# A change to a kernel

A Trainium2 kernel in Tile. Each change is traced through the code before it is run; then its result is given, and at the end why.

## The inputs

From the reference program:

~~~python
D_MODEL = 1024
BATCH = 1
SEQ = 512
DEPTH = 1
EPS = 1e-5
SSD_EXPAND = 2
D_SSD = SSD_EXPAND * D_MODEL
SSD_HEAD_DIM = 64
SSD_HEADS = D_SSD // SSD_HEAD_DIM
SSD_GROUPS = 4
SSD_STATE = 128
SSD_CONV = 4
SSD_CHUNK = 128
D_CONV_IN = D_SSD + 2 * SSD_GROUPS * SSD_STATE
POOL_WINDOWS = (2, 4, 8, 16)
N_POOL_GROUPS = len(POOL_WINDOWS)
D_POOL = D_MODEL
POOL_GROUP_DIM = D_POOL // N_POOL_GROUPS
N_BRANCHES = 2
IN_SPLITS = (D_SSD, D_CONV_IN, SSD_HEADS, D_POOL, N_BRANCHES * D_MODEL)
D_IN_PROJ = sum(IN_SPLITS)
N_EXPERTS = 32
TOP_K = 4
D_EXPERT = D_MODEL
SWIGLU_LIMIT = 7.0
SWIGLU_ALPHA = 1.702
MOE_BLOCK = 128
kernel_name = 'hybrid_ssd_pool_moe_adaln_block'
_first_inputs = setup_inputs
~~~

The reference program's inputs, by name, type and shape:

~~~text
x: float32 [1, 512, 1024]
c: float32 [1, 1024]
w_ada: float32 [1, 1024, 6144]
b_ada: float32 [1, 6144]
norm_mix_w: float32 [1, 1024]
w_in: float32 [1, 1024, 8224]
conv_w: float32 [1, 4, 3072]
conv_b: float32 [1, 3072]
dt_bias: float32 [1, 32]
a_log: float32 [1, 32]
d_skip: float32 [1, 32]
ssd_norm_w: float32 [1, 2048]
w_ssd_out: float32 [1, 2048, 1024]
w_pool: float32 [1, 4, 256, 256]
pool_scale: float32 [1, 1024]
w_pool_out: float32 [1, 1024, 1024]
w_out: float32 [1, 1024, 1024]
norm_ffn_w: float32 [1, 1024]
w_router: float32 [1, 1024, 32]
b_router: float32 [1, 32]
w_gu: float32 [1, 32, 1024, 2048]
b_gu: float32 [1, 32, 2048]
w_down: float32 [1, 32, 1024, 1024]
b_down: float32 [1, 32, 1024]
norm_final_w: float32 [1024]
~~~

## The kernel

This version passes the check below. Parts that the changes do not touch are left out, as marked.

~~~python
from contextlib import ExitStack
import numpy as np
import concourse.bass as bass
import concourse.tile as tile
from concourse import mybir
from concourse._compat import with_exitstack
F32 = mybir.dt.float32
F32R = mybir.dt.float32r
BF16 = mybir.dt.bfloat16
I32 = mybir.dt.int32
U32 = mybir.dt.uint32
AF = mybir.ActivationFunctionType
ALU = mybir.AluOpType
AX = mybir.AxisListType
PSUM = bass.MemoryType.PSUM
DRAM = bass.MemoryType.DRAM
P = 128
D = 1024
T = 512
NB = 4
KD = 8
NH = 32
NE = 32
EPS = 1e-5
LIM = 7.0
ALPHA = 1.702
C_ID, C_TRI, C_IOTA, C_RC, C_P, C_P5, C_B, C_PM, C_NP = 0, 128, 256, 385, 449, 450, 451, 455, 457
C_KR, C_KC, C_BD, C_CAP, C_H = 458, 490, 491, 495, 527
C_N = 528
C_STRI, C_E = 528, 656
C_ALL = 688
Q_CW, Q_CB, Q_SN, Q_PS, Q_NM, Q_C, Q_NF, Q_DS = 0, 96, 120, 136, 144, 152, 160, 168
Q_N = 184
R_AL, R_DB, R_BR = 0, 32, 64
R_N = 96
FIXED, SMALL = 1, 15
def room(r):
    return 192 if r == NE - 1 else 64 if FIXED <= r < FIXED + SMALL else P
def order_of_ranks():
    s, f = iter(range(FIXED, FIXED + SMALL)), iter(range(FIXED + SMALL, NE - 1))
    kinds = [s, s] + [f, s] * 5 + [None, s] + [f, s] * 5 + [f] * 5 + [s, s]
    return list(range(FIXED)) + [next(k) if k else NE - 1 for k in kinds]
@with_exitstack
def hybrid_block(ctx: ExitStack, tc: tile.TileContext, cst, cols, rows, xt, xf, wad0, wada, bada,
# ... lines 45 to 47 left out
    V, S, G, TE, SP = nc.vector, nc.scalar, nc.gpsimd, nc.tensor, nc.sync
    sb = ctx.enter_context(tc.tile_pool(name="sb", bufs=1))
    pm = ctx.enter_context(tc.tile_pool(name="pm", bufs=4, space=PSUM))
    dr = ctx.enter_context(tc.tile_pool(name="dr", bufs=1, space=DRAM))
    uid = [0]
    def T_(tag, cols_, dt=F32, parts=P):
        uid[0] += 1
        return sb.tile([parts, cols_], dt, tag=tag, name=f"{tag}_{uid[0]}")
    def bank(tag="mm"):
        uid[0] += 1
        return pm.tile([P, 512], F32, tag=tag, name=f"{tag}_{uid[0]}")
    class Halves:
        def __init__(self, tag):
            self.t, self.i = T_(tag, 1024), -1
        def __call__(self):
            self.i += 1
            o = self.i % 2 * 512
            return self.t[:, o:o + 512]
    class Rot:
        def __init__(self, tags):
            self.tags, self.i = tags, -1
        def __call__(self, cols_=512, dt=F32, parts=P):
            self.i += 1
            return T_(self.tags[self.i % len(self.tags)], cols_, dt, parts)
    def stt(out_, in0, s, in1, op0, op1):
        V.scalar_tensor_tensor(out_, in0, s, in1, op0, op1)
    def tt(out_, in0, in1, op):
        V.tensor_tensor(out_, in0, in1, op=op)
    def split(hi, lo, src):
        S.activation(hi, src, AF.Copy)
        V.tensor_tensor(lo, src, hi.bitcast(F32), op=ALU.subtract)
# ... lines 79 to 104 left out
    def load(src, tag=None, n=2048):
        r = T_(tag, n) if tag else raw(n)
        SP.dma_start(r, src)
        return r
    wh_rot, wl_rot = Rot(["wh0", "wh1"]), Rot(["wl0", "wl1"])
    def load_split(src, m=2048, r=None):
        r = r or load(src, n=m)
        hi, lo = wh_rot(m, F32R), wl_rot(m, F32R)
        for i in range(0, m, 1024):
            split(hi[:, i:i + 1024], lo[:, i:i + 1024], r[:, i:i + 1024])
        return hi, lo
# ... lines 116 to 124 left out
    ada_w.append([load(wad0[1, i], t) for i, t in enumerate(("r3", "r4"))])
    us.append(load(wu[1]))
    ada_w[1] += [load(wad0[1, i + 2], t) for i, t in enumerate(("S4", "S5"))]
    def xk(k):
        return xT[k // 4][:, (k % 4) * 512:(k % 4 + 1) * 512]
# ... lines 130 to 133 left out
    E = T_("E", 32, F32R)
# ... lines 135 to 140 left out
    y_d = dr.tile([T + P, D], F32, name="y_d")
    def ada_bias(ps, groups):
        for j, g in enumerate(groups):
            TE.matmul(ps[j * 32:(j + 1) * 32, :], E[0:64, g:g + 1].bitcast(F32).to_broadcast([64, 32]), b12.bitcast(F32),
                      start=True, stop=False)
    def rows_to_cols(row, n=4):
        pc = bank("ss")
        for i in range(4):
            TE.transpose(pc[:, i * 32 * n:(i + 1) * 32 * n], row[0:32 * n, i * P:(i + 1) * P], ident[0:32 * n, 0:32 * n])
        return pc[:, 0:P * n].rearrange("p (i j x) -> p j i x", i=4, j=n)[:, :, :, 0]
    def by4(t):
        return t.rearrange("p (j i) -> p j i", i=4)
# ... lines 153 to 161 left out
    S.activation(rstd, ssq, AF.Sqrt, bias=eps1, scale=1.0 / D)
# ... lines 163 to 167 left out
    def hh(k):
        return hhT[k // 4][:, (k % 4) * 512:(k % 4 + 1) * 512]
    def hl(k):
        return hlT[k // 4][:, (k % 4) * 512:(k % 4 + 1) * 512]
# ... lines 172 to 185 left out
    def make_h0(hf, sc):
        for k in range(4 * hf, 4 * hf + 4):
            sh_, sc_ = sc[:, k % 4:k % 4 + 1], sc[:, 4 + k % 4:5 + k % 4]
            if k % 2:
                S.activation(xk(k), xk(k), AF.Identity, scale=sc_, bias=sh_)
            else:
                V.tensor_scalar(xk(k), xk(k), sc_, sh_, op0=ALU.mult, op1=ALU.add)
            split(hh(k), hl(k), xk(k))
    def proj(ps, wh, wl, ks=range(KD)):
        for k in ks:
            a, b = wh[:, k * P:(k + 1) * P], wl[:, k * P:(k + 1) * P]
            TE.matmul(ps, a, hh(k), start=k == 0, stop=False)
            TE.matmul(ps, a, hl(k), start=False, stop=False)
            TE.matmul(ps, b, hh(k), start=False, stop=k == KD - 1)
# ... lines 200 to 202 left out
    wu2.append(load_split(None, r=us[1]))
    first = [[(bank("mm"), whi[:, i:i + 1024], wlo[:, i:i + 1024]) for i in (0, 1024)] for whi, wlo in wu2]
    def first_products(pair, ks):
        for k in ks:
            for f in first[pair]:
                proj(*f, [k])
# ... lines 209 to 216 left out
    GV = T_("GV", NB * NE * 3, BF16)
# ... lines 218 to 224 left out
    def early():
        zt = T_("q15", 512)
        V.memset(zt, 0.0)
        for n in range(2):
            G.dma_start(y_d[T:T + P, n * 512:(n + 1) * 512], zt)
        SP.dma_start(wrt, wr)
        br = raw(1536)
        for r in range(4):
            SP.dma_start(br[r * 32:(r + 1) * 32, :], ball[:, (r // 2) * 1536:(r // 2 + 1) * 1536])
        S.activation(bt, br, AF.Copy)
        for r in (32, 96):
            V.tensor_tensor(bt[r:r + 32, :], br[r:r + 32, :], bt[r:r + 32, :].bitcast(F32), op=ALU.subtract)
    def v3(ap):
        return ap.rearrange("p (c h) -> p c h", c=NB)
    def rowb(o):
        return rw[:, o:o + NH].unsqueeze(1).to_broadcast([P, NB, NH])
    dt, negA, a2 = T_("dt", P), T_("negA", NH), T_("a2", 2 * P)
    ac, dte, eac, cdk = T_("ac", P), T_("dte", P), T_("eac", P), T_("cdk", P)
    AH = T_("AH", 512, F32R, parts=64)
    def make_dt():
        w = load(wdt, n=256)
        ps = bank("mm")
# ... lines 247 to 259 left out
        S.activation(da, da, AF.Exp, scale=-1.0)
        V.tensor_scalar(dq, da, 2.0, None, op0=ALU.add)
# ... lines 262 to 287 left out
    mod_d = dr.tile([8, 512], F32, name="mod_d")
    colf = T_("colf", 16)
    lb = T_("lb", NE)
    accs = []
    def other_ada(r, tag):
        acc = T_(tag, 512)
        for hf in range(2):
            w = load(wada[r, hf])
            for k in range(4):
                kk = hf * 4 + k
                wk = w[:, k * 512:(k + 1) * 512]
                if kk == 0:
                    V.tensor_scalar(acc, wk, ca[:, 0:1], None, op0=ALU.mult)
                else:
                    stt(acc, wk, ca[:, kk:kk + 1], acc, ALU.mult, ALU.add)
        accs.append(acc)
    def ada_rows(r0, scales):
        n = len(scales)
        ps = bank("mm")
# ... lines 307 to 317 left out
    def router_weights():
        pl_ = bank("ss")
        for k in range(KD):
            TE.matmul(pl_[:, 0:NE], colf[:, k:k + 1].to_broadcast([P, P]), wrt[:, k * NE:(k + 1) * NE], start=k == 0, stop=k == KD - 1)
        tt(lb, pl_[:, 0:NE], rw[:, R_BR:R_BR + NE], ALU.add)
        stt(colf[:, 8:16], colf[:, 8:16], 1.0, qc[:, Q_NF:Q_NF + 8], ALU.add, ALU.mult)
        tt(wrt.rearrange("p (k e) -> p k e", k=KD), wrt.rearrange("p (k e) -> p k e", k=KD),
           colf[:, 8:16].unsqueeze(2).to_broadcast([P, KD, NE]), ALU.mult)
    yp_d = dr.tile([KD, P, 512], F32, name="yp_d")
    ys_d = dr.tile([KD, P, 512], F32, name="ys_d")
# ... lines 328 to 330 left out
    def ph(k):
        return p2h[k // 4][:, (k % 4) * 512:(k % 4 + 1) * 512]
    def pl(k):
        return p2l[k // 4][:, (k % 4) * 512:(k % 4 + 1) * 512]
    u_rot, s_rot = Rot(["q4", "q5"]), Rot(["q6", "q7", "q8"])
    pph, ppl = Rot(["q9", "q10", "q11", "q12"]), Rot(["q13", "q14", "q15", "q16"])
    def pooled(ps, gi):
# ... lines 338 to 346 left out
        m = s_rot()
        stt(m[:, win:512], s[:, win:512], 1.0 / win, u[:, win:512], ALU.mult, ALU.subtract)
        tt(m[:, 0:win], s[:, 0:win], cs[:, C_RC + gi * 16:C_RC + gi * 16 + win], ALU.mult)
        tt(m[:, 0:win], m[:, 0:win], u[:, 0:win], ALU.subtract)
        hi, lo = pph(512, F32R), ppl(512, F32R)
        split(hi, lo, m)
        return hi, lo
    def pool_out(gi, pp):
        for o in range(2):
# ... lines 356 to 363 left out
            pc = qc[:, Q_PS + f:Q_PS + f + 1]
            S.activation(ph(f), ps, AF.Copy, scale=pc)
            stt(pl(f), ps, pc, ph(f).bitcast(F32), ALU.mult, ALU.subtract)
    before = None
    for gi in range(4):
        if gi < 2:
            pss = [f[0] for f in first[gi]]
        else:
            whi, wlo = load_split(wu[gi])
            pss = [bank("mm") for i in range(2)]
            for i in range(2):
                proj(pss[i], whi[:, i * 1024:(i + 1) * 1024], wlo[:, i * 1024:(i + 1) * 1024])
        if gi == 1:
            wplh, wpll = T_("r3", 2048, F32R), T_("r4", 2048, F32R)
            split(wplh, wpll, load(wpl))
        if before:
            pool_out(*before)
        before = gi, [pooled(ps, gi) for ps in pss]
    make_dt()
    pool_out(*before)
    for jj in range(4):
        whi, wlo = load_split(wpo[jj])
        for i in range(2):
# ... lines 387 to 394 left out
            st = st_rot()
            S.activation(st, ps, AF.Copy)
            SP.dma_start(yp_d[j], st)
        other_ada(jj, ("q9", "q10", "q13", "q14")[jj])
    V.tensor_copy(by4(colf[:, 0:8]), rows_to_cols(ada_rows(0, [0.5, 0.5, 1.0, 1.0]))[:, 2:4])
    th_rot, eac_rot = Rot(["q7"]), Rot(["q4", "q5"])
    dec_rot, xw_rot, H_rot = Rot(["q8", "q9", "q10"]), Rot(["q13", "q14"]), Rot(["q11", "q12", "q15"])
    def conv(ps, j, acc):
        S.activation(acc, ps, AF.Identity, scale=cwh[:, j * 4 + 3:j * 4 + 4], bias=cwh[:, Q_CB + j:Q_CB + j + 1])
        for s in (1, 2, 3):
            stt(acc[:, s:512], ps[:, 0:512 - s], cwh[:, j * 4 + 3 - s:j * 4 + 4 - s], acc[:, s:512], ALU.mult, ALU.add)
        t = th_rot()
        S.activation(t, acc, AF.Tanh)
        stt(acc, t, 1.0, acc, ALU.add, ALU.mult)
    def c3(ap):
        return ap.rearrange("p (c l) -> p c l", c=NB)
    def hb(src, g8, n, c=None):
        v = v3(src)
        if c is None:
            return v[:, :, g8:g8 + n].unsqueeze(3).to_broadcast([P, NB, n, 64])
        return v[:, c, g8:g8 + n].unsqueeze(2).to_broadcast([P, n, 64])
    def h4(ap):
        return ap.rearrange("p c (h q) -> p c h q", q=64)
    def h3(ap):
        return ap.rearrange("p (h q) -> p h q", q=64)
    bcs, xys, zs = {}, {}, {}
    def proj_bc(g):
# ... lines 422 to 429 left out
        for c in range(NB):
            TE.transpose(pb[:, c * P:(c + 1) * P], Bf[:, c * P:(c + 1) * P], ident)
        S.activation(Bt, pb, AF.Copy)
        pcb = bank("ss")
        for c in range(NB):
            TE.matmul(pcb[:, c * P:(c + 1) * P], Bf[:, c * P:(c + 1) * P], Cf[:, c * P:(c + 1) * P], start=True, stop=True)
        tt(c3(CB), c3(pcb), tri.unsqueeze(1).to_broadcast([P, NB, P]), ALU.mult)
        bcs[g] = (Cf, Bt, CB)
    def proj_xs(g):
        Xd, y = T_("S4", 2048), T_("S5", 2048)
        for ii in range(2):
            whi, wlo = load_split(wx[g * 3 + 1 + ii])
            for i2 in range(2):
# ... lines 443 to 448 left out
                for c in range(NB):
                    TE.transpose(px[:, c * P:(c + 1) * P], xs[:, c * P:(c + 1) * P], ident)
                fs = slice(i * P, (i + 1) * P)
                hs = 8 * g + 2 * i
                tt(h4(c3(Xd)[:, :, fs]), h4(c3(px)), hb(dt, hs, 2), ALU.mult)
        xys[g] = (Xd, y)
    def proj_z(g):
        z = T_(("S6", "r4")[g % 2], 2048)
        for ii in range(2):
            whi, wlo = load_split(wz[g * 2 + ii])
            for i2 in range(2):
                ps = bank("mm")
                proj(ps, whi[:, i2 * 1024:(i2 + 1) * 1024], wlo[:, i2 * 1024:(i2 + 1) * 1024])
                zc = z[:, (ii * 2 + i2) * 512:(ii * 2 + i2 + 1) * 512]
                S.activation(zc, ps, AF.Tanh, scale=0.5)
                stt(zc, zc, 1.0, ps, ALU.add, ALU.mult)
        zs[g] = z
    yhl = {}
    def ssd(g):
        (Cf, Bt, CB), (Xd, y), z = bcs[g], xys[g], zs[g]
        Hs = [None]
        for c in range(NB - 1):
            xw = xw_rot()
            tt(h3(xw), h3(c3(Xd)[:, c, :]), hb(dte, 8 * g, 8, c), ALU.mult)
            pst = bank("ss")
            TE.matmul(pst, Bt[:, c * P:(c + 1) * P], xw, start=True, stop=True)
            H = H_rot()
            if c == 0:
                S.activation(H, pst, AF.Copy)
            else:
                tt(h3(H), h3(Hs[c]), hb(cdk, 8 * g, 8, c), ALU.mult)
                tt(H, H, pst, ALU.add)
            Hs.append(H)
        for hp in range(4):
            decs, eCs = [], []
            for h2 in range(2):
                hg = 8 * g + hp * 2 + h2
                pseg = bank("ss")
                TE.matmul(pseg, E[0:64, hg:hg + 1].to_broadcast([64, P]), AH, start=True, stop=True)
                dec, eC = dec_rot(), eac_rot()[:, 0:384]
                for c in range(NB):
                    S.activation(dec[:, c * P:(c + 1) * P], pseg[:, c * P:(c + 1) * P], AF.Relu, scale=-1.0,
                                 bias=ac[:, c * NH + hg:c * NH + hg + 1])
                S.activation(eC, pseg[:, P:512], AF.Exp)
                S.activation(dec, dec, AF.Exp, scale=-1.0)
                tt(dec, dec, CB, ALU.mult)
                tt(eC, eC, Cf[:, P:512], ALU.mult)
                decs.append(dec)
                eCs.append(eC)
            py = bank("ss")
            for c in range(NB):
                cc = slice(c * P, (c + 1) * P)
                hs = [slice(hp * P + h2 * 64, hp * P + h2 * 64 + 64) for h2 in range(2)]
                for h2 in range(2):
                    TE.matmul(py[h2 * 64:(h2 + 1) * 64, cc], c3(Xd)[:, c, hs[h2]], decs[h2][:, cc], start=True, stop=c == 0)
                for h2 in range(2 if c else 0):
                    TE.matmul(py[h2 * 64:(h2 + 1) * 64, cc], Hs[c][:, hs[h2]], eCs[h2][:, (c - 1) * P:c * P], start=False, stop=True)
            fs = slice(hp * 512, (hp + 1) * 512)
            f = 4 * g + hp
            stt(y[:, fs], y[:, fs], qc[:, Q_DS + f:Q_DS + f + 1], py, ALU.mult, ALU.add)
# ... lines 509 to 513 left out
        for c in range(NB):
            TE.matmul(pss[:, c:c + 1], z[:, c * P:(c + 1) * P], ones[:, 0:1], start=True, stop=True)
        ss4 = T_("ss4", 4)
        S.activation(ss4, pss[:, 0:4], AF.Sqrt, bias=eps4, scale=1.0 / 512.0)
        V.reciprocal(ss4, ss4)
        prs = bank("ss")
        for c in range(NB):
            TE.matmul(prs[:, c * P:(c + 1) * P], ss4[:, c:c + 1].to_broadcast([P, P]), ident, start=True, stop=True)
        yh, yl = T_("S7", 2048, F32R), T_("S8", 2048, F32R)
        for i in range(4):
            fs = slice(i * 512, (i + 1) * 512)
            stt(y[:, fs], y[:, fs], qc[:, Q_SN + 4 * g + i:Q_SN + 4 * g + i + 1], prs, ALU.mult, ALU.mult)
            split(yh[:, fs], yl[:, fs], y[:, fs])
        yhl[g] = (yh, yl)
    def ssd_out(g, sink):
        yh, yl = yhl[g]
        for jh in range(2):
            whi, wlo = load_split(wso[g * 2 + jh])
            for j4 in range(4):
                ps = bank("mm")
                for i in range(4):
                    c0 = (j4 * 4 + i) * P
                    a, b = whi[:, c0:c0 + P], wlo[:, c0:c0 + P]
                    fs = slice(i * 512, (i + 1) * 512)
                    TE.matmul(ps, a, yh[:, fs], start=i == 0, stop=False)
                    TE.matmul(ps, a, yl[:, fs], start=False, stop=False)
                    TE.matmul(ps, b, yh[:, fs], start=False, stop=i == 3)
                sink(jh * 4 + j4, ps)
    def add_up(g):
        def f(j, ps):
            st = st_rot()
            S.activation(st, ps, AF.Copy)
            if g == 0:
                G.dma_start(ys_d[j], st)
            else:
                G.dma_start(ys_d[j], st, accum_op=ALU.add)
        return f
    gt_rot = Rot(["q6", "q7"])
    def gate(whi, wlo, i):
        ps = bank("mm")
        proj(ps, whi[:, i * 1024:(i + 1) * 1024], wlo[:, i * 1024:(i + 1) * 1024])
        t = gt_rot()
        S.activation(t, ps, AF.Tanh, scale=0.5)
        return t
    proj_bc(0)
    proj_xs(0)
    other_ada(4, "q6")
    proj_z(0)
    other_ada(5, "q16")
    V.tensor_copy(by4(colf[:, 8:16]), rows_to_cols(ada_rows(4, [1.0, 1.0]), 2))
    for g in range(3):
        ssd(g)
# ... lines 566 to 568 left out
        if g < 2:
            other_ada(6 + g, ("q6", "q16")[g])
        if g == 1:
            ada_rows(6, [1.0, 1.0])
        ssd_out(g, add_up(g))
    ssd(3)
    mpt = [T_("S6", 2048), T_("bc0", 2048)]
    def mp(j):
        return mpt[j // 4][:, (j % 4) * 512:(j % 4 + 1) * 512]
# ... lines 578 to 587 left out
    def ysum(j):
        return yst[j // 4][:, (j % 4) * 512:(j % 4 + 1) * 512]
    def last(j, ps):
        SP.dma_start(ysum(j), ys_d[j])
        tt(ysum(j), ysum(j), ps, ALU.add)
    ssd_out(3, last)
    gam = [T_("q11", 512), T_("q12", 512)]
    gaf = [T_("q8", 512), T_("q9", 512)]
    for n in range(2):
# ... lines 597 to 600 left out
    for j in range(KD):
# ... lines 602 to 606 left out
        for i in range(2):
            fs = slice(j * 256, (j + 1) * 256)
            split(mhT[i][:, fs], mlT[i][:, fs], t[:, i * 256:(i + 1) * 256])
    x2t = [T_("S0", 2048), T_("S1", 2048)]
    x2 = [x2t[b // 2][:, (b % 2) * D:(b % 2 + 1) * D] for b in range(NB)]
    for b in range(NB):
        SP.dma_start(x2[b], xt[b * P:(b + 1) * P, :])
    def weights(e):
        def of(w, lo_, hi_):
            return w[e, lo_:hi_, :] if isinstance(e, int) else w[bass.ds(e, 1), lo_:hi_, :].squeeze(0)
        return dict(wu=lambda k: of(wgu, k * P, (k + 1) * P), got={},
                    wd=lambda c: of(wdn, c * 256, (c + 1) * 256).rearrange("(k p) d -> p k d", p=P))
    order = order_of_ranks()
    big = order.index(NE - 1)
    tab, wts, rk = {}, {}, {}
    def weights_of(u):
        if u not in wts:
            wts[u] = weights(order[u] if u < FIXED else
                             SP.value_load(rk["eidi"][0:1, order[u]:order[u] + 1], min_val=0, max_val=NE - 1))
        return wts[u]
    ring, kept = ["bc0", "S4", "S5", "r0", "r1", "r2", "S7", "r3"], ["S0", "S8"]
    nload = [0, 0]
    wsp = []
    def fetch(w, kind, k, t=None):
        if t is None:
            t = ring.pop(0)
            if t not in ("S7", "r3"):
                ring.append(t)
        r = T_(t, 2048)
        SP.dma_start(r if kind == "wu" else r.rearrange("p (k d) -> p k d", k=2), w[kind](k))
        return r
    def eload(w, kind, k):
        return w["got"].pop((kind, k), None) or fetch(w, kind, k)
    def esplit(r):
        if not wsp:
            wsp.extend([T_(f"w{p}{i}", 2048, F32R) for i in range(2)] for p in "hl")
        i, o = nload[1] // 2 % 2, nload[1] % 2 * 1024
        nload[1] += 1
        hi, lo = (w[i][:, o:o + 1024] for w in wsp)
        if nload[1] <= 4:
            V.tensor_copy(hi[:, 0:1], sts[0]["ixf"])
            V.tensor_copy(lo[:, 0:1], sts[0]["ixf"])
        split(hi, lo, r)
        return hi, lo
    sts, xs_ = {}, {}
    ahead = []
    h_d = dr.tile([T, D], F32, name="h_d")
    xet = T_("S6", 2048)
    G.memset(xet, 0.0)
    xe2 = [xet[:, 0:D], xet[:, D:2 * D]]
    ss2, r2 = T_("ss2", 2 * NB), T_("rst", NB)
    lg, mx, ix = T_("lg", NB * NE), T_("mx", NB * 8), T_("ix", NB * 8, U32)
    xr_rot, xg_rot, h_rot = Rot(["q10", "q15", "q16"]), Rot(["q5", "q6", "q7"]), Rot(["S2", "S3"])
    plg = bank("ss")
    Mb, posm = T_("Mb", NB * NE, BF16), T_("posm", NB * NE)
    oh = T_("q4", 512)
    mxv, ixv = mx.rearrange("p (b k) -> p b k", b=NB), ix.rearrange("p (b k) -> p b k", b=NB)
    ohv = oh.rearrange("p (b k e) -> p b k e", b=NB, k=4)
    ohe = oh.rearrange("p (b k e) -> p b e k", b=NB, k=4)
    def make_h(b):
        h = h_rot(1024)
        S.activation(h, x2[b], AF.Copy, scale=r2[:, b:b + 1])
        S.dma_start(h_d[b * P:(b + 1) * P, :], h)
    def route(b):
        tt(ohv[:, b], i32c.unsqueeze(1).to_broadcast([P, 4, NE]), ixv[:, b, 0:4].unsqueeze(2).to_broadcast([P, 4, NE]), ALU.is_equal)
        bs = slice(b * NE, (b + 1) * NE)
        with nc.allow_low_precision("sums of zeros and ones"):
            V.tensor_reduce(Mb[:, bs], ohe[:, b], axis=AX.X, op=ALU.add)
        po = plg[:, P + b * NE:P + (b + 1) * NE]
        for b2 in range(b + 1):
            TE.matmul(po, strib if b2 == b else onesb, Mb[:, b2 * NE:(b2 + 1) * NE], start=b2 == 0, stop=b2 == b)
        stt(posm[:, bs], po, 1.0, Mb[:, bs], ALU.add, ALU.mult)
    def prefetch(i0, i1):
        w = weights_of(0)
        for i in range(i0, i1):
            w["got"]["wu" if i < KD else "wd", i % KD] = fetch(w, "wu" if i < KD else "wd", i % KD, kept[i - KD] if i >= KD else None)
    prefetch(0, 3)
    for n in range(2):
        w2 = [load_split(wo[n * 2 + hf]) for hf in range(2)]
        if n == 1:
            prefetch(3, 6)
        for b in range(NB):
            ps = bank("mm")
            for k in range(KD):
                ks = slice((k % 4) * 512, (k % 4 + 1) * 512)
                a, bb = w2[k // 4][0][:, ks], w2[k // 4][1][:, ks]
                mo = k * 256 + b % 2 * P
                mh_, ml_ = mhT[b // 2][:, mo:mo + P], mlT[b // 2][:, mo:mo + P]
                TE.matmul(ps, mh_, a, start=k == 0, stop=False)
                TE.matmul(ps, mh_, bb, start=False, stop=False)
                TE.matmul(ps, ml_, a, start=False, stop=k == KD - 1)
            t = xg_rot()
            tt(t, ps, gam[n], ALU.mult)
            xs = x2[b][:, n * 512:(n + 1) * 512]
            tt(xs, xs, t, ALU.add)
            pt = bank("ss")
            for k in range(4):
                TE.transpose(pt[:, k * P:(k + 1) * P], xs[:, k * P:(k + 1) * P], ident)
            xr = xr_rot()
            S.activation(xr, pt, AF.Copy)
            S.activation(t, xs, AF.Square, accum_out=ss2[:, 2 * b + n:2 * b + n + 1])
            be = slice(b * NE, (b + 1) * NE)
            for k in range(4):
                kk = n * 4 + k
                TE.matmul(plg[:, be], xr[:, k * P:(k + 1) * P], wrt[:, kk * NE:(kk + 1) * NE], start=k == 0, stop=k == 3)
            if n == 0:
                V.tensor_copy(lg[:, be], plg[:, be])
                continue
            rb = r2[:, b:b + 1]
            tt(rb, ss2[:, 2 * b:2 * b + 1], ss2[:, 2 * b + 1:2 * b + 2], ALU.add)
            S.activation(rb, rb, AF.Sqrt, bias=eps1, scale=1.0 / D)
            V.reciprocal(rb, rb)
            tt(lg[:, be], plg[:, be], lg[:, be], ALU.add)
            stt(lg[:, be], lg[:, be], rb, lb, ALU.mult, ALU.add)
            V.max(mx[:, b * 8:(b + 1) * 8], lg[:, be])
            V.max_index(ix[:, b * 8:(b + 1) * 8], mx[:, b * 8:(b + 1) * 8], lg[:, be])
            make_h(b)
            SP.dma_start(y_d[b * P:(b + 1) * P, :], x2[b])
            route(b)
            if b == 1:
                prefetch(6, 9)
    if probe:
        for b in range(NB):
            SP.dma_start(out[b * P:(b + 1) * P, :], x2[b])
        return
    pcn = bank("ss")
    for b in range(NB):
        TE.matmul(pcn[:, 0:NE], onesb, Mb[:, b * NE:(b + 1) * NE], start=b == 0, stop=b == NB - 1)
    e4, sm, cnt = T_("e4", 4 * NB), T_("sm", NB), T_("cnt", NE)
    e4v = e4.rearrange("p (b k) -> p b k", b=NB)
    posv = posm.rearrange("p (b e) -> p b e", b=NB)
    gt = T_("q5", P)
    def gates():
        V.tensor_copy(cnt, pcn[:, 0:NE])
        tt(e4v, mxv[:, :, 0:4], mxv[:, :, 0:1].to_broadcast([P, NB, 4]), ALU.subtract)
        S.activation(e4, e4, AF.Exp)
        V.tensor_reduce(sm, e4v, axis=AX.X, op=ALU.add)
        V.reciprocal(sm, sm)
        tt(e4v, e4v, sm.unsqueeze(2).to_broadcast([P, NB, 4]), ALU.mult)
        tt(ohv, ohv, e4v.unsqueeze(3).to_broadcast([P, NB, 4, NE]), ALU.mult)
        V.tensor_reduce(v3(gt), ohe, axis=AX.X, op=ALU.add)
    def rank():
        w = T_("q16", 512)
        kr, lt, cc, kc, rc = w[:, 384:416], w[:, 416:448], w[:, 448:449], w[:, 449:450], w[:, 450:451]
        pc = bank("ss")
        ms = T_("q12", 5 * NE, BF16)
        with nc.allow_low_precision("sums of zeros and ones"):
            V.tensor_reduce(ms[:, P:P + NE], Mb.rearrange("p (b e) -> p e b", b=NB), axis=AX.X, op=ALU.add)
        V.tensor_copy(v3(ms[:, 0:P]), ms[:, P:P + NE].unsqueeze(1).to_broadcast([P, NB, NE]))
        TE.matmul(pc[:, 0:1], ms[:, 0:P], onesb[:, 0:1], start=True, stop=True)
        stt(kr, cnt, float(NE), cs[:, C_KR:C_KR + NE], ALU.mult, ALU.add)
        V.tensor_copy(cc, pc[:, 0:1])
        stt(kc, cc, float(NE), cs[:, C_KC:C_KC + 1], ALU.mult, ALU.add)
        V.tensor_scalar(lt, kr, kc, None, op0=ALU.is_lt)
        V.tensor_reduce(rc, lt, axis=AX.X, op=ALU.add)
        RM = T_("E", NE, F32R)
        V.tensor_scalar(RM, i32c, rc, None, op0=ALU.is_equal)
        bd = w[:, 256:384]
        tt(v3(bd), RM.bitcast(F32).unsqueeze(1).to_broadcast([P, NB, NE]),
           cs[:, C_BD:C_BD + NB].unsqueeze(2).to_broadcast([P, NB, NE]), ALU.mult)
        rk.update(w=w, RM=RM, bd=bd, cc=cc)
    def turn_routing():
        w, RM = rk["w"], rk["RM"].bitcast(F32)
        pt = bank("ss")
        TE.transpose(pt[:, 0:P], posm, ident)
        TE.transpose(pt[:, P:2 * P], gt, ident)
        TE.matmul(pt[:, 256:288], cs[0:32, C_PM:C_PM + 1].to_broadcast([32, P]), RM[0:32, :], start=True, stop=True)
        TE.matmul(pt[:, 288:320], rk["cc"][0:32, :].to_broadcast([32, P]), RM[0:32, :], start=True, stop=True)
        S.activation(w[:, 0:256], pt[:, 0:256], AF.Copy)
        t = T_("lg", P)
        V.tensor_copy(t[:, 0:64], pt[:, 256:320])
        rk.update(eid=t[:, 0:NE], cnt=t[:, NE:2 * NE], tmp=t[:, 64:128], eidi=T_("mx", NE, I32))
        V.tensor_copy(rk["eidi"], pt[:, 256:288])
    def permute():
        w = rk["w"]
        pp = bank("ss")
        TE.matmul(pp[:, 0:P], w[:, 0:P], rk["bd"], start=True, stop=True)
        TE.matmul(pp[:, P:2 * P], w[:, P:2 * P], rk["bd"], start=True, stop=True)
        pos = T_("posm", P)
        V.tensor_copy(pos, pp[:, 0:P])
        g = w[:, 384:512]
        V.tensor_copy(g, pp[:, P:2 * P])
        for c in range(3):
            V.tensor_copy(GVv[:, :, :, c], v3(g))
            if c < 2:
                tt(v3(g), v3(g), GVv[:, :, :, c], ALU.subtract)
        rk["pos"] = pos.rearrange("p (b e) -> p b e", b=NB)
    def overflow_table():
        cap = cs[:, C_CAP:C_CAP + NE]
        ex, dcap, deid = rk["tmp"][:, 0:NE], rk["tmp"][:, NE:2 * NE], rk["eid"]
        nbk, tmp = T_("nbk", NE), T_("tmpe", NE)
        tt(ex, rk["cnt"], cap, ALU.subtract)
        V.tensor_scalar(nbk, ex, 0.0, None, op0=ALU.is_gt)
        for lim in (128.0, 256.0, 384.0):
# ... lines 801 to 804 left out
        V.memset(dcap, 0.0)
        tt(dcap[:, 0:NE - 1], cap[:, 1:NE], cap[:, 0:NE - 1], ALU.subtract)
        stt(dcap, nbk, -128.0, dcap, ALU.mult, ALU.add)
        tt(tmp[:, 0:NE - 1], deid[:, 1:NE], deid[:, 0:NE - 1], ALU.subtract)
        V.memset(tmp[:, NE - 1:NE], 0.0)
        le = T_("q16", 512)
        lev = le.rearrange("p (u e) -> p u e", u=16)
        tt(lev, ce.unsqueeze(1).to_broadcast([P, 16, NE]), iota[:, 0:16].unsqueeze(2).to_broadcast([P, 16, NE]), ALU.is_le)
        ruf, euf, ubase, eui, novi = T_("ruf", 16), T_("euf", 16), T_("ubase", 16), T_("eui", 16, I32), T_("novi", 1, I32)
        V.tensor_reduce(ruf, lev, axis=AX.X, op=ALU.add)
        V.tensor_scalar(ruf, ruf, float(NE - 1), None, op0=ALU.min)
        V.tensor_copy(novi, ce[:, NE - 1:NE])
        lew = T_("q15", 512)
        lwv = lew.rearrange("p (u e) -> p u e", u=16)
        tt(lwv, lev, dcap.unsqueeze(1).to_broadcast([P, 16, NE]), ALU.mult)
        V.tensor_reduce(ubase, lwv, axis=AX.X, op=ALU.add)
        stt(ubase, iota[:, 0:16], 128.0, ubase, ALU.mult, ALU.add)
        V.tensor_scalar(ubase, ubase, float(room(0)), None, op0=ALU.add)
        tt(lwv, lev, tmp.unsqueeze(1).to_broadcast([P, 16, NE]), ALU.mult)
        V.tensor_reduce(euf, lwv, axis=AX.X, op=ALU.add)
        V.tensor_copy(eui, euf)
        return ruf, euf, ubase, eui, novi
    x_rot, a_rot = Rot(["S2", "S3"]), Rot(["S7", "r3"])
    g_rot, t_rot, l_rot = Rot(["q4", "q5"]), Rot(["q6", "q7"]), Rot(["q10", "q15"])
    turned_rot = Rot(["q11"])
    class Op:
        def __init__(self, t, half):
            self.t, self.half = t, half
            if half:
                self.c = [t[:, k % 4 * P + k // 4 * 64:k % 4 * P + k // 4 * 64 + 64] for k in range(KD)]
            else:
                self.h, self.l = ([t[:, r * 1024 + k * P:r * 1024 + (k + 1) * P] for k in range(KD)] for r in range(2))
    def op_of(rot, half):
        return Op(rot(512) if half else rot(2048, F32R), half)
    h_d2, y_d2 = (d.rearrange("t (h n) -> (t h) n", h=2) for d in (h_d, y_d))
    def slots(i, pos, half, xe):
# ... lines 841 to 848 left out
        ps = bank("ss")
# ... lines 850 to 863 left out
        if i != 0:
            G.indirect_dma_start(xe, None, src, bass.IndirectOffsetOnAxis(ap=idx, axis=0), bounds_check=lim, oob_is_err=False)
        st.update(idx=idx, ixf=ix_[:, 0:1])
        return st
    def slot_gates(st, gv, ps=None):
        ps = ps or st["ps"]
        for b in range(NB):
            TE.matmul(ps[:, 2:5], st["s4"][:, b * P:(b + 1) * P], gv(b), start=b == 0, stop=b == NB - 1)
        st["gate"] = T_(f"gate_{st['n']}", 1)
        V.tensor_reduce(st["gate"], ps[:, 2:5], axis=AX.X, op=ALU.add)
    def turn_tile(src, tag="ss"):
        pt = bank(tag)
        for k in range(4):
            TE.transpose(pt[:, k * P:(k + 1) * P], src[:, k * P:(k + 1) * P], ident)
        return pt
    def norm_cols(out_, pt, k0, w):
        for k in range(4):
            for i in range(P // w):
                f = k0 + k + 4 * i
                o = slice(k * P + i * w, k * P + (i + 1) * w)
                S.activation(out_[:, o], pt[:, o], AF.Identity, scale=colf[:, 8 + f:9 + f], bias=colf[:, f:f + 1])
    def turn(st, rot):
        x = op_of(rot, st["half"])
        if st["half"]:
            norm_cols(x.t, turn_tile(st["xe"], "mm"), 0, 64)
            return x
        for n in range(2):
            a, b = x.t[:, n * 512:(n + 1) * 512], x.t[:, 1024 + n * 512:1024 + (n + 1) * 512]
            t = turned_rot()
            norm_cols(t, turn_tile(st["xe"][:, n * 512:(n + 1) * 512], "mm"), 4 * n, P)
            split(a, b, t)
        return x
    def rows_of(ps, n):
        return ps[n // 2][n % 2 * 64:n % 2 * 64 + 64, :]
    def biases(x, ps, sel, n0):
        for n in range(len(ps) * (2 if x.half else 1)):
            r, c = (n0 + n) // 3 * 64, (n0 + n) % 3 * 512
            one, rows = sel[r:r + 64, :], bt[r:r + 64, c:c + 512]
            if x.half:
                TE.matmul(rows_of(ps, n), one.bitcast(F32).to_broadcast([64, 64]), rows.bitcast(F32), start=True, stop=False)
            else:
                TE.matmul(ps[n], one.to_broadcast([64, P]), rows, start=True, stop=False)
    def products(x, ps, k, hl, o, n0=0):
        stop = k == KD - 1
        if x.half:
            for i in range(2):
                TE.matmul(rows_of(ps, n0 + i), x.c[k], hl[:, o + i * 512:o + (i + 1) * 512], start=False, stop=stop)
            return
        hi, lo = hl
        for i in range(2):
            p, h, l = ps[n0 + i], hi[:, i * 512:(i + 1) * 512], lo[:, i * 512:(i + 1) * 512]
            TE.matmul(p, x.h[k], h, start=False, stop=False)
            TE.matmul(p, x.h[k], l, start=False, stop=False)
            TE.matmul(p, x.l[k], h, start=False, stop=stop)
    def pieces(r, full):
        for o in (0, 1024):
            yield o, esplit(r[:, o:o + 1024]) if full else None
    def up(xs, sel, w, hooks):
        pss = [[bank("ss" if i else "mm") for _ in range(2 if x.half else 4)] for i, x in enumerate(xs)]
        for x, ps in zip(xs, pss):
            biases(x, ps, sel, 0)
        for k in range(KD):
            r = eload(w, "wu", k)
            for o, hl in ahead.pop(0) if ahead else pieces(r, not xs[0].half):
                for x, ps in zip(xs, pss):
                    products(x, ps, k, r if x.half else hl, o, o // 512)
            for f in hooks.get(k, ()):
                f()
        return pss
    def down(aTs, sel, w, hooks):
        pss = [[bank("ss") for _ in range(1 if aT.half else 2)] for aT in aTs]
        for aT, ps in zip(aTs, pss):
            biases(aT, ps, sel, 4)
        for c in range(4):
            r = eload(w, "wd", c)
            for k2, (o, hl) in enumerate(pieces(r, not aTs[0].half)):
                for aT, ps in zip(aTs, pss):
                    products(aT, ps, c * 2 + k2, r if aT.half else hl, o)
            for f in hooks.get(c, ()):
                f()
        return pss
    def act_rows(pg, pl_):
        g, t, l = g_rot(), t_rot(), l_rot()
        V.tensor_scalar(g, pg, LIM, None, op0=ALU.min)
        S.activation(t, g, AF.Tanh, scale=ALPHA / 2)
        V.tensor_scalar(l, pl_, LIM, -LIM, op0=ALU.min, op1=ALU.max)
        stt(t, t, 1.0, g, ALU.add, ALU.mult)
        stt(l, l, 1.0, t, ALU.add, ALU.mult)
        return l
    def act_turn(l, aT, n):
        pt = turn_tile(l)
        if aT.half:
            S.activation(aT.t, pt, AF.Copy, scale=0.5)
            return
        a, b = aT.t[:, n * 512:(n + 1) * 512], aT.t[:, 1024 + n * 512:1024 + (n + 1) * 512]
        S.activation(a, pt, AF.Copy, scale=0.5)
        stt(b, pt, 0.5, a.bitcast(F32), ALU.mult, ALU.subtract)
    def acts(ps, aT):
        h = len(ps) // 2
        return [lambda n=n: act_turn(act_rows(ps[n], ps[n + h]), aT, n) for n in range(h)]
    def send(ps, st, tag="y"):
        half, y = st["half"], T_(tag, 512 if st["half"] else 1024)
        for n, p in enumerate(ps):
            yn = y[:, n * 512:(n + 1) * 512]
            S.activation(yn, p, AF.Copy, scale=st["gate"])
            G.tensor_tensor(yn, yn, gaf2[0] if half else gaf[n], op=ALU.mult)
        dst, lim = (y_d2, 2 * (T + P) - 1) if half else (y_d, T + P - 1)
        G.indirect_dma_start(dst, bass.IndirectOffsetOnAxis(ap=st["idx"], axis=0), y, None, bounds_check=lim, compute_op=ALU.add)
    def spread(ps, st):
        half, w = st["half"], 512 * len(ps)
        c, sT, y = x_rot(2 * w, F32R), T_(("q10", "q15")[st["n"] % 2], 512, F32R), T_("y", w)
        V.tensor_scalar(sT, io512[0], st["ixf"], None, op0=ALU.is_equal)
        for n, p in enumerate(ps):
            ns = slice(n * 512, (n + 1) * 512)
            stt(y[:, ns], p, st["gate"], gaf2[0] if half else gaf[n], ALU.mult, ALU.mult)
            split(c[:, ns], c[:, w + n * 512:w + (n + 1) * 512], y[:, ns])
        if half:
            return [(sT[n * 64:(n + 1) * 64, :], [c[n * 64:(n + 1) * 64, r * 512:(r + 1) * 512] for r in range(2)]) for n in range(2)]
        return [(sT, [c[:, r * 1024 + n * 512:r * 1024 + (n + 1) * 512] for r in range(2)]) for n in range(2)]
    sums = [(b, n) for b in range(NB) for n in range(2)]
    opened = []
    def add_part(i, j):
        b, n = sums[j]
        sT, cr = parts[i][n]
        for r in range(2):
            TE.matmul(opened[j], sT[:, b * P:(b + 1) * P], cr[r], start=i + r == 0, stop=i + r == 2)
    def open_sums(j0, j1):
        for j in range(j0, j1):
            opened.append(bank("mm" if len(opened) < 4 else "ss"))
            add_part(0, j)
    rf, fin = T_("rf", 4 * NB), []
    def warm():
        S.activation(rf[0:64, 0:1], parts[0][0][1][0][:, 0:1].bitcast(F32), AF.Sqrt, scale=0.0, bias=eps1[0:64, :])
        fin.extend([T_("q12", 512), T_("b12", 512)])
        for n in range(2):
            SP.dma_start(fin[n], nfin[n * 512:(n + 1) * 512].partition_broadcast(P))
    def tabled(u):
# ... lines 1001 to 1006 left out
        V.tensor_scalar(eo, i32c, ec[:, 1:2], None, op0=ALU.is_equal)
        gvt = T_("q16", 512)
        pv = gvt[:, 0:P].rearrange("p (b e) -> p b e", b=NB)
        tt(pv, rk["pos"], eo.unsqueeze(1).to_broadcast([P, NB, NE]), ALU.mult)
        V.tensor_reduce(pu, pv, axis=AX.X, op=ALU.add)
        V.tensor_scalar(pu, pu, ub, None, op0=ALU.subtract)
        gvx = gvt[:, P:P + 384].rearrange("p (b c e) -> p b c e", b=NB, c=3)
        for b in range(NB):
# ... lines 1015 to 1018 left out
        V.tensor_scalar(eT, cs[:, C_PM:C_PM + 2], ec[:, 0:1], None, op0=ALU.is_equal)
        return dict(pos=lambda b: pu[:, b:b + 1], gv=lambda b: gvu[:, b * 3:(b + 1) * 3], sel=eT[:, 0:1], **weights(ev))
    def pos_of(u):
        pv = posv if u < FIXED else rk["pos"]
        return lambda b: pv[:, b, order[u]:order[u] + 1]
    def gv_of(u):
        return lambda b: GVv[:, b, order[u], :]
    def sel_of(u):
        return rk["RM"][:, order[u]:order[u] + 1]
    def prep(u):
        if u < NE:
            sts[u] = slots(u, pos_of(u), room(order[u]) == 64, xe2[u % 2])
            if u >= FIXED:
                slot_gates(sts[u], gv_of(u))
    def turned(u):
        if u < NE:
            xs_[u] = [turn(sts[u], x_rot)]
    def prep_x():
        pu, xx = T_("pu", 4), T_("q16", 512)
        G.memset(xx, 0.0)
        V.tensor_scalar(pu, rk["pos"][:, :, NE - 1], 128.0, None, op0=ALU.subtract)
        sts["x"] = slots("x", lambda b: pu[:, b:b + 1], True, xx)
        slot_gates(sts["x"], gv_of(big))
    def turned_x():
        xs_[big].append(turn(sts["x"], Rot(["q12"])))
    def first_gates():
        for u in range(FIXED):
            slot_gates(sts[u], gv_of(u), bank("ss"))
    def first_rows():
        x, s0 = Op(x_rot(2048, F32R), False), T_("q13", 512)
        pg = [bank("mm") for _ in range(2)]
        for p in pg:
            TE.matmul(p, strib[:, 0:1].to_broadcast([P, P]), onesb[:, 0:1].to_broadcast([P, 512]), start=True, stop=False)
        for b in range(NB):
            o = s0[:, b * P:(b + 1) * P]
            V.tensor_scalar(o, iota1, posv[:, b, 0:1], r2[:, b:b + 1], op0=ALU.is_equal, op1=ALU.mult)
            for k in range(KD):
                TE.matmul(pg[k // 4][:, k % 4 * P:(k % 4 + 1) * P], x2[b][:, k * P:(k + 1) * P], o, start=False, stop=b == NB - 1 and k % 4 == 3)
        for n in range(2):
            t = T_(("q11", "q12")[n], 512)
            for k in range(4):
                f, ks = n * 4 + k, slice(k * P, (k + 1) * P)
                S.activation(x.h[f], pg[n][:, ks], AF.Identity, scale=colf[:, 8 + f:9 + f], bias=colf[:, f:f + 1])
                V.tensor_scalar(t[:, ks], pg[n][:, ks], colf[:, 8 + f:9 + f], colf[:, f:f + 1], op0=ALU.mult, op1=ALU.add)
            tt(x.t[:, 1024 + n * 512:1024 + (n + 1) * 512], t, x.t[:, n * 512:(n + 1) * 512].bitcast(F32), ALU.subtract)
        xs_[0] = [x]
    gaf2, io512 = [], []
    def late():
        tab.update(zip(("ruf", "euf", "ubase", "eui", "novi"), overflow_table()))
        gaf2.append(T_("q13", 512))
        for n in range(2):
            S.dma_start(gaf2[0][n * 64:(n + 1) * 64, :], mod_d[6 + n].partition_broadcast(64))
        io512.append(T_("q14", 512))
        for b in range(NB):
            V.tensor_scalar(io512[0][:, b * P:(b + 1) * P], iota, float(b * P), None, op0=ALU.add)
    first_rows()
    prep(0)
    prefetch(9, 10)
    ring[0:0] = ["r4", "S1"]
    gates()
    rank()
    ahead.append(list(pieces(weights_of(0)["got"]["wu", 0], True)))
    extra = {0: {0: [turn_routing], 1: [permute], 2: [lambda: prep(1)], 6: [first_gates, lambda: prep(2)]},
             1: {6: [late]}}
    prev, parts, pend, begin = None, [], [], []
    for u in range(NE + 1):
        hooks = {}
        if u < NE:
            w, sel = weights_of(u), sel_of(u)
            pre = {k: list(f) for k, f in extra.get(u, {}).items()}
            if u != 0:
                pre.setdefault(0, []).append(lambda: prep(u + 2))
            if u == big - 2:
                pre.setdefault(4, []).append(prep_x)
            if pend:
                pre[1] = pend + pre.get(1, [])
                pend = []
            for n, f in enumerate(begin):
                pre[n] = [f] + pre.get(n, [])
            begin = []
            pss = up(xs_[u], sel, w, pre)
            aTs = [op_of(a_rot, xs_[u][0].half)]
            hooks = {n: [f] for n, f in enumerate(acts(pss[0], aTs[0]))}
            if u == big:
                aTs.append(op_of(Rot(["b12"]), True))
                lx = act_rows(*pss[1])
                hooks[0].insert(0, lambda: act_turn(lx, aTs[1], 0))
            hooks[2] = hooks.get(2, []) + [lambda: turned(u + 1)]
            if u == big - 1:
                hooks[3] = hooks.get(3, []) + [turned_x]
        if u == NE:
            hooks = {0: [warm, lambda: open_sums(0, 3)], 1: [lambda: open_sums(3, 5)], 2: [lambda: open_sums(5, 7)]}
        if prev is None:
            ls = [act_rows(pss[0][n], pss[0][n + 2]) for n in range(2)]
            begin = [lambda n=n, l=l, a=aTs[0]: act_turn(l, a, n) for n, l in enumerate(ls)]
            turned(1)
        else:
            v, aT0 = prev
            if v == 0:
                ring.extend(kept)
            psd = down(aT0, sel_of(v), weights_of(v), hooks)
            if u >= NE - 1:
                parts.append(spread(psd[0], sts[v]))
            else:
                send(psd[0], sts[v])
                if len(psd) > 1:
                    pend.append(lambda p=psd[1]: send(p, sts["x"], "q16"))
        if u < NE:
            prev = (u, aTs)
# ... lines 1128 to 1134 left out
    def norm(b, ot, src):
        rb = rf[:, 4 * b:4 * b + 3]
        for n in range(2):
            S.activation(ot[:, n * 512:(n + 1) * 512], src[n], AF.Square, accum_out=rb[:, n:n + 1])
        tt(rb[:, 2:3], rb[:, 0:1], rb[:, 1:2], ALU.add)
        S.activation(rb[:, 2:3], rb[:, 2:3], AF.Sqrt, bias=eps1, scale=1.0 / D)
        V.reciprocal(rb[:, 2:3], rb[:, 2:3])
        for n in range(2):
            stt(ot[:, n * 512:(n + 1) * 512], src[n], rb[:, 2:3], fin[n], ALU.mult, ALU.mult)
        SP.dma_start(out[b * P:(b + 1) * P, :], ot)
    o_rot = Rot(["y", "S2", "S3", "S6"])
    for b in range(NB):
        tn = [t0[b][:, n * 512:(n + 1) * 512] for n in range(2)]
# ... lines 1148 to 1151 left out
    with tc.For_i(0, nov, 1) as i:
        w = tabled(bass.ds(i, 1))
        xet = T_("S6", 2048)
        G.memset(xet, 0.0)
        st = slots(0, w["pos"], False, xet[:, 0:D])
        slot_gates(st, w["gv"])
        x = turn(st, x_rot)
# ... lines 1159 to 1193 left out
def _layout(i):
    A = np.ascontiguousarray
    def tiles(w):
        return w.reshape(KD, P, w.shape[1] // P, P).transpose(2, 1, 0, 3)
    def pairs(t):
        return t.reshape(-1, 2, P, 1024).transpose(0, 2, 1, 3).reshape(-1, P, 2048)
    def halves(w):
        n = w.shape[1] // 512
        return w.reshape(2, 4, P, n, 512).transpose(3, 0, 2, 1, 4).reshape(n, 2, P, 2048)
    x, w_in = i["x"][0], i["w_in"][0]
    fcol = lambda v: v.reshape(-1, P).T
    cols = np.concatenate([
        i["conv_w"][0].reshape(4, 24, P).transpose(2, 1, 0).reshape(P, 96), fcol(i["conv_b"][0]),
# ... lines 1207 to 1210 left out
    d = dict(
# ... lines 1212 to 1216 left out
        wdt=A(w_in[:, 5120:5152].reshape(KD, P, NH).transpose(1, 0, 2).reshape(P, 256)),
        wu=A(pairs(tiles(w_in[:, 5152:6176]))),
        wg=A(pairs(tiles(w_in[:, 6176:8224]))),
        wso=A(i["w_ssd_out"][0].reshape(4, 4, P, 2, 4, P).transpose(0, 3, 2, 4, 1, 5).reshape(8, P, 2048)),
# ... lines 1221 to 1228 left out
_NAMES = ["cst", "cols", "rows", "xt", "xf", "wad0", "wada", "bada", "wx", "wz", "wdt", "wu", "wg", "wso", "wpl", "wpo", "wo",
          "nfin", "wr", "ball", "wgu", "wdn"]
def kernel(**inputs):
    import concourse.bacc as bacc
    from concourse.bass_utils import run_bass_kernel_spmd
    arrays = _layout({k: np.asarray(v) for k, v in inputs.items()})
    nc = bacc.Bacc("TRN2", target_bir_lowering=False, num_devices=1)
    args = [nc.dram_tensor(f"in_{n}", arrays[n].shape, mybir.dt.from_np(arrays[n].dtype), kind="ExternalInput").ap()
            for n in _NAMES]
    args.append(nc.dram_tensor("out_0", (T, D), F32, kind="ExternalOutput").ap())
    with tile.TileContext(nc) as tc:
        hybrid_block(tc, *args)
    r = run_bass_kernel_spmd(nc, [{f"in_{n}": arrays[n] for n in _NAMES}], core_ids=[0])
    return r.results[0]["out_0"].reshape(1, T, D)
~~~

## The check

Each version is built for the chip and then run in the instruction-level simulator with its race detector on. The run must end, and the outputs must be finite and agree with the reference within bounds. A version can fail by a data race, a semaphore race, a deadlock, NaN or inf, wrong values, a read of memory that it has not written, or a refusal by the build. The simulator fills memory that was never written with NaN and refuses most reads of bytes that still belong to an earlier tile. Tile gives a tile its slot at its first write; tiles of one tag take their slots in the order in which the code first writes them, while other ready work may be reordered; a deadlock over slots is found when the kernel is built.

## Change 1, to the kernel above

~~~diff
--- before.py
+++ after.py
@@ -644,19 +644,17 @@
         nload[1] += 1
         hi, lo = (w[i][:, o:o + 1024] for w in wsp)
         if nload[1] <= 4:
-            V.tensor_copy(hi[:, 0:1], sts[0]["ixf"])
-            V.tensor_copy(lo[:, 0:1], sts[0]["ixf"])
+            V.tensor_copy(hi[:, 0:1], mark[0])
+            V.tensor_copy(lo[:, 0:1], mark[0])
         split(hi, lo, r)
-        return hi, lo
+        return [[w[:, n:n + 512] for n in (0, 512)] for w in (hi, lo)]
+    mark = []
     sts, xs_ = {}, {}
     ahead = []
     h_d = dr.tile([T, D], F32, name="h_d")
-    xet = T_("S6", 2048)
-    G.memset(xet, 0.0)
-    xe2 = [xet[:, 0:D], xet[:, D:2 * D]]
     ss2, r2 = T_("ss2", 2 * NB), T_("rst", NB)
     lg, mx, ix = T_("lg", NB * NE), T_("mx", NB * 8), T_("ix", NB * 8, U32)
-    xr_rot, xg_rot, h_rot = Rot(["q10", "q15", "q16"]), Rot(["q5", "q6", "q7"]), Rot(["S2", "S3"])
+    xr_rot, xg_rot, ht = Rot(["q10", "q15"]), Rot(["q5", "q6", "q7"]), T_("S3", 2048)
     plg = bank("ss")
     Mb, posm = T_("Mb", NB * NE, BF16), T_("posm", NB * NE)
     oh = T_("q4", 512)
@@ -664,7 +662,7 @@
     ohv = oh.rearrange("p (b k e) -> p b k e", b=NB, k=4)
     ohe = oh.rearrange("p (b k e) -> p b e k", b=NB, k=4)
     def make_h(b):
-        h = h_rot(1024)
+        h = ht[:, b % 2 * D:(b % 2 + 1) * D]
         S.activation(h, x2[b], AF.Copy, scale=r2[:, b:b + 1])
         S.dma_start(h_d[b * P:(b + 1) * P, :], h)
     def route(b):
@@ -680,7 +678,18 @@
         w = weights_of(0)
         for i in range(i0, i1):
             w["got"]["wu" if i < KD else "wd", i % KD] = fetch(w, "wu" if i < KD else "wd", i % KD, kept[i - KD] if i >= KD else None)
+    def first_piece():
+        r = weights_of(0)["got"]["wu", 0]
+        f, y = T_("S6", 2048, F32R), T_("y", 1024, F32R)
+        lo = [T_("q14", 512, F32R), T_("q16", 512, F32R)]
+        split(f[:, 0:1024], f[:, 1024:2048], r[:, 0:1024])
+        S.activation(y, r[:, 1024:2048], AF.Copy)
+        for i in range(2):
+            tt(lo[i], r[:, 1024 + i * 512:1536 + i * 512], y[:, i * 512:(i + 1) * 512].bitcast(F32), ALU.subtract)
+        ahead.append([(0, [[f[:, o + i * 512:o + (i + 1) * 512] for i in range(2)] for o in (0, 1024)]),
+                      (1024, [[y[:, i * 512:(i + 1) * 512] for i in range(2)], lo])])
     prefetch(0, 3)
+    first_piece()
     for n in range(2):
         w2 = [load_split(wo[n * 2 + hf]) for hf in range(2)]
         if n == 1:
@@ -737,7 +746,6 @@
     posv = posm.rearrange("p (b e) -> p b e", b=NB)
     gt = T_("q5", P)
     def gates():
-        V.tensor_copy(cnt, pcn[:, 0:NE])
         tt(e4v, mxv[:, :, 0:4], mxv[:, :, 0:1].to_broadcast([P, NB, 4]), ALU.subtract)
         S.activation(e4, e4, AF.Exp)
         V.tensor_reduce(sm, e4v, axis=AX.X, op=ALU.add)
@@ -746,7 +754,7 @@
         tt(ohv, ohv, e4v.unsqueeze(3).to_broadcast([P, NB, 4, NE]), ALU.mult)
         V.tensor_reduce(v3(gt), ohe, axis=AX.X, op=ALU.add)
     def rank():
-        w = T_("q16", 512)
+        w = T_("q15", 512)
         kr, lt, cc, kc, rc = w[:, 384:416], w[:, 416:448], w[:, 448:449], w[:, 449:450], w[:, 450:451]
         pc = bank("ss")
         ms = T_("q12", 5 * NE, BF16)
@@ -754,6 +762,7 @@
             V.tensor_reduce(ms[:, P:P + NE], Mb.rearrange("p (b e) -> p e b", b=NB), axis=AX.X, op=ALU.add)
         V.tensor_copy(v3(ms[:, 0:P]), ms[:, P:P + NE].unsqueeze(1).to_broadcast([P, NB, NE]))
         TE.matmul(pc[:, 0:1], ms[:, 0:P], onesb[:, 0:1], start=True, stop=True)
+        V.tensor_copy(cnt, pcn[:, 0:NE])
         stt(kr, cnt, float(NE), cs[:, C_KR:C_KR + NE], ALU.mult, ALU.add)
         V.tensor_copy(cc, pc[:, 0:1])
         stt(kc, cc, float(NE), cs[:, C_KC:C_KC + 1], ALU.mult, ALU.add)
@@ -911,7 +920,7 @@
             return
         hi, lo = hl
         for i in range(2):
-            p, h, l = ps[n0 + i], hi[:, i * 512:(i + 1) * 512], lo[:, i * 512:(i + 1) * 512]
+            p, h, l = ps[n0 + i], hi[i], lo[i]
             TE.matmul(p, x.h[k], h, start=False, stop=False)
             TE.matmul(p, x.h[k], l, start=False, stop=False)
             TE.matmul(p, x.l[k], h, start=False, stop=stop)
@@ -1054,13 +1063,14 @@
             V.tensor_scalar(o, iota1, posv[:, b, 0:1], r2[:, b:b + 1], op0=ALU.is_equal, op1=ALU.mult)
             for k in range(KD):
                 TE.matmul(pg[k // 4][:, k % 4 * P:(k % 4 + 1) * P], x2[b][:, k * P:(k + 1) * P], o, start=False, stop=b == NB - 1 and k % 4 == 3)
+        mark.append(s0[:, T - 1:T])
+        ts = [T_("q11", 512), T_("q12", 512)]
+        for k in range(4):
+            ks = slice(k * P, (k + 1) * P)
+            S.activation(ts[0][:, ks], pg[0][:, ks], AF.Identity, scale=colf[:, 8 + k:9 + k], bias=colf[:, k:k + 1])
+            V.tensor_scalar(ts[1][:, ks], pg[1][:, ks], colf[:, 12 + k:13 + k], colf[:, 4 + k:5 + k], op0=ALU.mult, op1=ALU.add)
         for n in range(2):
-            t = T_(("q11", "q12")[n], 512)
-            for k in range(4):
-                f, ks = n * 4 + k, slice(k * P, (k + 1) * P)
-                S.activation(x.h[f], pg[n][:, ks], AF.Identity, scale=colf[:, 8 + f:9 + f], bias=colf[:, f:f + 1])
-                V.tensor_scalar(t[:, ks], pg[n][:, ks], colf[:, 8 + f:9 + f], colf[:, f:f + 1], op0=ALU.mult, op1=ALU.add)
-            tt(x.t[:, 1024 + n * 512:1024 + (n + 1) * 512], t, x.t[:, n * 512:(n + 1) * 512].bitcast(F32), ALU.subtract)
+            split(x.t[:, n * 512:(n + 1) * 512], x.t[:, 1024 + n * 512:1024 + (n + 1) * 512], ts[n])
         xs_[0] = [x]
     gaf2, io512 = [], []
     def late():
@@ -1072,13 +1082,17 @@
         for b in range(NB):
             V.tensor_scalar(io512[0][:, b * P:(b + 1) * P], iota, float(b * P), None, op0=ALU.add)
     first_rows()
-    prep(0)
     prefetch(9, 10)
     ring[0:0] = ["r4", "S1"]
-    gates()
+    ahead.append(list(pieces(weights_of(0)["got"]["wu", 1], True)))
     rank()
-    ahead.append(list(pieces(weights_of(0)["got"]["wu", 0], True)))
-    extra = {0: {0: [turn_routing], 1: [permute], 2: [lambda: prep(1)], 6: [first_gates, lambda: prep(2)]},
+    xe2 = []
+    def rows_from_here():
+        xet = T_("S6", 2048)
+        G.memset(xet, 0.0)
+        xe2.extend([xet[:, 0:D], xet[:, D:2 * D]])
+    extra = {0: {0: [gates, turn_routing], 1: [rows_from_here, permute], 2: [lambda: prep(1)], 4: [lambda: prep(0)],
+                 6: [first_gates, lambda: prep(2)]},
              1: {6: [late]}}
     prev, parts, pend, begin = None, [], [], []
     for u in range(NE + 1):
~~~

### Trace

**1. Hunks in order.**
- `esplit`: the `V.tensor_copy` source becomes `mark[0]`, and the return value becomes nested 512-wide slices. Tags wh0, wh1, wl0, wl1.
- `xe2` and the S6 memset leave the early code. `xr_rot` loses q16. `h_rot` becomes one tile `ht` in S3.
- `make_h` writes halves of `ht` by `b % 2`.
- `first_piece` is new: S6, y, q14 and q16, plus an entry in `ahead`.
- The `cnt` copy from `pcn` moves from `gates` to `rank`. `rank`'s `w` moves from q16 to q15.
- `products` indexes `hi[i]`, `lo[i]`.
- `first_rows` appends `mark`, gives ScalarE bank `pg[0]` and VectorE bank `pg[1]`, and uses `split`.
- `prep(0)` moves to hook 4, `gates` to hook 0, and `rows_from_here` is hook 1. The early split is now of `("wu", 1)`.

**2. Does `mark[0]` exist, finite, before the first `esplit`?** `first_rows()` runs `mark.append(s0[:, T - 1:T])`, with T = 512, so it is column 511. Trip b = 3 writes s0 columns 384..511 by `is_equal` then `mult` with `r2`, all finite. The first `esplit` comes from `pieces(... ["wu", 1] ...)`, after that call. Trips nload 0,1 use wh0/wl0 halves 0 and 1024; trips 2,3 (k = 2) use wh1/wl1. All four marks precede `late` (u = 1, hook 6), where q13 becomes `gaf2`. `split` then overwrites the marked column.

**3. Shapes through `ahead`.** `up(0)` pops entry one at k = 0 and entry two at k = 1. Entry one: at o = 0, `f[:, 0:512]`, `f[:, 512:1024]` as hi and `f[:, 1024:1536]`, `f[:, 1536:2048]` as lo; at o = 1024, the two halves of `y` and the list `lo`. `products` takes `hi[i], lo[i]`, 512 wide each. `pieces` yields the same nesting from `esplit`, for k = 1, for k = 2..7 and in `down`. `eload` still pops `("wu", 0)`, whose tile goes unread there, harmlessly. `first_piece` follows `prefetch(0, 3)`, so `got` holds key 0.

**4. `first_piece` values and dtypes.** `split(f[:, 0:1024], f[:, 1024:2048], r[:, 0:1024])` writes hi and the remainder. `y` is the F32R copy of `r[:, 1024:2048]`, and each `lo[i]` subtracts the matching 512 columns of `y`. All matmul operands are F32R tiles written as F32R, in SBUF, as legal as the existing `split`.

**5. Lifetimes of S6, y, q14, q16.** All are read only by k = 0 products. Hook 1 then memsets a new S6 tile, `io512` takes q14 at u = 1, and `send` takes y later. With q16 gone from `xr_rot` and from `rank`, no printed line between `first_piece` and k = 0 writes q16. The slots keep their sizes: S6 and S3 2048, y 1024, q14 and q16 512, so space does not grow.

**6. `rank`'s `w` in q15.** The earlier q15 user, `xr`, is finished by its matmuls. The next printed user is `l_rot`, after `up(0)`. `w` is last read by `permute` at hook 1, ahead of that.

**7. `ht`.** b = 0 and b = 2 share columns 0..1023; the DMA for b = 0 reads them before b = 2 writes, a same-tile WAR that Tile orders. S3's next tile is x of `turned(1)`, which waits for release of `ht`.

**8. `first_rows` arithmetic.** k = 0..3: `ts[0]` uses scale 8+k and bias k; `ts[1]` uses 12+k and 4+k, equal to the old f = 4+k. hi goes to `x.t[:, n*512..]` and lo to 1024 higher, as `Op` expects. ScalarE reads one `pg` bank and VectorE the other, so no two engines read one bank × quadrant, the collision the Trainium skill's PSUM page describes.

**9. `gates` after `rank`.** `rank` needs `Mb`, `cnt` and `pcn`, none of which `gates` makes any longer; `cnt` is copied before `stt(kr, cnt, ...)`. `gates` precedes `turn_routing` inside hook 0, so `gt` is written before its transpose, and `mxv` is read before tag mx becomes `eidi`. `oh` (q4) and `gt` (q5) are done with before `g_rot` takes those tags after `up(0)`.

**10. `prep(0)` after `permute`.** `pos_of(0)` uses `posv`, the old posm tile. `permute` at hook 1 does `pos = T_("posm", P)` and writes it, with bufs=1. Does the late read hang or see new bytes? The old tile's release depends on all its accessors, `prep(0)` included, so `V.tensor_copy(pos, ...)` waits for `prep(0)`'s reads. They stay correct if those reads can run ahead of it. A cycle needs them to wait on something after `pos`.

**11. What those reads wait for.** The inputs of `slots(0)` are `posv` and constants as far as printed; the tags of `s4` and of its scratch are in omitted lines. `prep(1)` at hook 2 needs the new `pos`. If its `s4` shared one tag with `prep(0)`'s, first-write order would put 1 before 0 and close a cycle. The passing code writes s4 of 0, then s4 of 1, and still reads s4 of 0 in `first_gates` at hook 6, which suggests separate tags without proving them; `T_(f"gate_{st['n']}", 1)` shows tiles named per slot. Printed code already depends on such reordering: `prefetch(6, 9)` fetches index 8 into S0 while `first_rows` still reads `x2[0]` from S0 later. PSUM `ss` has four buffers, and the posm read needs none of them unless an omitted line says so.

**12. `prep(0)` position otherwise.** `xe2` is filled at hook 1, before `prep(1)` (hook 2), `prep(0)` (4) and `prep(2)` (6). The gather is skipped for i = 0. `first_gates` at hook 6 follows `prep(0)` and comes before `prep(2)`. `send` for 0 uses `idx` at u = 1, later. If `slots` chose tags by a call counter, the order 1, 0, 2 would matter; unseen.

**13. Weighing.** No printed access lacks an order, a writer or a legal operand. The riskiest access is the posm read of step 10: the release rule keeps its data right, and only unseen tags in `slots` could turn it into a build deadlock. The forecast is a pass, with deadlock as the main alternative.

Verdict before the run: it passes the check (chance of passing: 66 in 100).

### Result

The version passed the check.

## Why change 1 passed

A near version deadlocked:

~~~text
DeadlockException: Deadlock detected!
Tile S6_765_5310 (needed by I-5311, InstMemset from kernel.py::1092) is waiting for a slot of tag 'S6' of pool 'sb' (bufs=1); all of that tag's slots are held by S6_683_4727.
Tile q14_820_5675 (needed by I-5676, InstTensorScalarPtr from kernel.py::1083) is waiting for a slot of tag 'q14' of pool 'sb' (bufs=1); all of that tag's slots are held by q14_685_4729.
Tile q16_754_5246 (needed by I-5253, InstTensorScalarPtr from kernel.py::73) is waiting for a slot of tag 'q16' of pool 'sb' (bufs=1); all of that tag's slots are held by q16_686_4730.
[cut]
~~~

From that version to this one:

~~~diff
--- before.py
+++ after.py
@@ -755,5 +755,5 @@
         V.tensor_reduce(v3(gt), ohe, axis=AX.X, op=ALU.add)
     def rank():
-        w = T_("q16", 512)
+        w = T_("q15", 512)
         kr, lt, cc, kc, rc = w[:, 384:416], w[:, 416:448], w[:, 448:449], w[:, 449:450], w[:, 450:451]
         pc = bank("ss")
~~~

It holds because `rank` takes its scratch as `w = T_("q15", 512)`. `first_piece` keeps `lo` in q14 and q16 until the k = 0 products of `up(0)` read it. Those products add to banks that `biases` opens with `start=True`, so they follow it. `biases` reads `sel_of(0)`, a column of `rk["RM"]`, which `rank` builds from `rc`, a slice of `w`.

With `w` in q16 and one buffer per tag, this closes a ring: `w` needs `lo` released, `lo` needs the k = 0 products, they need the bias matmul, and that needs `RM`, hence `w`.

The message names the q16 link: q16_754_5246, needed by I-5253, waits while q16_686_4730 holds the slot. I-5253 is likely `stt(kr, cnt, ...)`, the first write of `w`; the holder is likely `lo[1]`. The S6 and q14 waits are likely consequences, with `f` and `lo[0]` kept by the same unrun products. That a tile takes its slot at its first write is stated in the check, the single slot per tag is the code's `bufs=1`, and the message shows the slots still held.

In q15 the previous printed tile is an `xr`, last read by router matmuls that need nothing from `rank`, so the ring is open.

On a chip. No chip run of this version is shown, and a pass in the simulator leaves that open.

The trace in hindsight. The forecast was right. Steps 5 and 6 decided it: q16 stays free of writers until k = 0, and `w` follows a finished `xr` in q15. Neither says that `RM` feeds `biases` ahead of the k = 0 products, so the danger in q16 went unnamed, and step 13 ranks the posm read as riskiest.

Step 5 is false in "All are read only by k = 0 products": `split` also reads `f[:, 0:1024]`, and the `tt` that forms `lo` reads `y`. Both reads come earlier, so nothing changes.

Steps 10 to 12 rest on the left-out `slots`, and step 11 guesses its tags. The pass settles that moving `prep(0)` behind `permute` causes no build deadlock.

To carry over. When a change parks an operand in a one-buffer tag until a later matmul, check every tile first written in that tag after the operand and before that matmul: if that matmul, or the bias matmul that opens its bank, depends on such a tile, the build deadlocks.
